# A change to a kernel

A Trainium2 kernel in Tile for eight cores. Each change is traced through the code before it is run; then its result is given, and at the end why.

## The inputs

From the reference program:

~~~python
D_MODEL = 1024
BATCH = 1
SEQ = 256
DEPTH = 2
GRID_W = 64
CTX_LEN = 256
EPS = 1e-6
CONV_CH = 512
CONV_WIDTH = 31
N_HEADS = 8
HEAD_DIM = 64
V_DIM = 2 * HEAD_DIM
QK_W = N_HEADS * 2 * HEAD_DIM
ATTN_W = N_HEADS * V_DIM
Q_BLOCK = 128
ROPE_BASE = 10000.0
POOL_CH = 512
POOL_WINDOWS = (2, 4, 8, 16)
POOL_GROUP = POOL_CH // len(POOL_WINDOWS)
N_BRANCH = 3
D_FF = -(-(8 * D_MODEL) // (3 * 256)) * 256
N_MOD = 6
COL_A = 0
COL_Q = COL_A + 2 * CONV_CH
COL_K = COL_Q + QK_W
COL_V = COL_K + QK_W
COL_P = COL_V + ATTN_W
COL_G = COL_P + POOL_CH
IN_W = COL_G + N_BRANCH * D_MODEL
kernel_name = "hybrid_conv_diffattn_pool_dit_block"
~~~

The reference program's inputs, by name, type and shape, before any split over the cores:

~~~text
x: bfloat16 [1, 256, 1024]
c: bfloat16 [1, 1024]
ctx: bfloat16 [1, 256, 1024]
c_ctx: bfloat16 [1024]
w_mod: bfloat16 [2, 1024, 6144]
b_mod: bfloat16 [2, 6144]
g_pre_mix: bfloat16 [2, 1024]
g_post_mix: bfloat16 [2, 1024]
w_in: bfloat16 [2, 1024, 7680]
b_gate: bfloat16 [2, 3072]
conv_w: bfloat16 [2, 31, 512]
conv_b: bfloat16 [2, 512]
conv_ln_g: bfloat16 [2, 512]
conv_ln_b: bfloat16 [2, 512]
w_conv_out: bfloat16 [2, 512, 1024]
lam_q1: bfloat16 [2, 64]
lam_k1: bfloat16 [2, 64]
lam_q2: bfloat16 [2, 64]
lam_k2: bfloat16 [2, 64]
subln_g: bfloat16 [2, 128]
w_attn_out: bfloat16 [2, 1024, 1024]
w_pool_group: bfloat16 [2, 4, 128, 128]
pool_scale: bfloat16 [2, 512]
w_pool_out: bfloat16 [2, 512, 1024]
w_out: bfloat16 [2, 1024, 1024]
g_pre_ffn: bfloat16 [2, 1024]
g_post_ffn: bfloat16 [2, 1024]
w_ffn_in: bfloat16 [2, 1024, 5632]
w_ffn_out: bfloat16 [2, 2816, 1024]
~~~

## The kernel

This version passes the check below. Parts that the changes do not touch are left out, as marked.

~~~python
import math
import numpy as np
import concourse.bass as bass
import concourse.tile as tile
from concourse import mybir
from concourse.masks import make_identity
BF = mybir.dt.bfloat16
F16 = mybir.dt.float16
F32 = mybir.dt.float32
ACT = mybir.ActivationFunctionType
ALU = mybir.AluOpType
AX = mybir.AxisListType
# ... lines 13 to 17 left out
def _rope_tables():
# ... lines 19 to 23 left out
    for p in range(128):
# ... lines 25 to 27 left out
        sg = -1.0 if j < 16 else 1.0
# ... lines 29 to 46 left out
def kernel(tc, ins, outs):
# ... lines 48 to 54 left out
    es = ExitStack()
    with es:
        es.enter_context(tc.manual_schedule(engines={mybir.EngineType.PE, mybir.EngineType.Activation, mybir.EngineType.DVE}))
# ... lines 58 to 60 left out
        sm = es.enter_context(tc.sbuf_pool(name="sm", bufs=3))
        psp = es.enter_context(tc.psum_pool(name="psp", bufs=8))
        def ps(name, shape=(128, 512), dt=F32):
            return psp.tile(list(shape), dt, name=name, tag="ps")
        def exch(dst, src, pattern, kind, stream, sizes=None):
            with tc.collective(replica_groups=GROUPS, shared_outs=[dst], sems=1, stream=stream) as cc:
                (r,) = cc.sems
                inc = cc.remote_dma_broadcast_einops(dst, src, remote_sem=r, sizes=sizes, **{kind: pattern})
                cc.wait_inc(r, inc, acquire=[dst])
# ... lines 70 to 81 left out
        W = [dict(), dict()]
        def win(l, key, cols):
            n = sum(c[1] for c in cols)
            t = wp.tile([128, 8, n], BF, name=f"w_{key}{l}")
            o = 0
            src = ins["w_in"][l].rearrange("(k p) c -> p k c", p=128)
            for base, n_ in cols:
                ld(t[:, :, o:o + n_], src[:, :, bass.ds(pid * n_ + base, n_)])
                o += n_
            W[l][key] = t
        def wmod_a(l):
            t = wp.tile([128, 8, 256], BF, name=f"wma{l}", tag="wma", bufs=1)
            ld(t[:], ins["w_mod"][l].rearrange("(k p) c -> p k c", p=128)[:, :, bass.ds(pid * 256, 256)])
            W[l]["ma"] = t
        def wmod_b(l):
            t = act.tile([128, 8, 512], BF, name=f"wmb{l}", tag="wmb", bufs=1)
# ... lines 98 to 100 left out
            W[l]["mb"] = t
        def wrest1(l):
            t = wp.tile([128, 4, 128], BF, name=f"w_yc{l}")
            ld(t[:], ins["w_pool_out"][l].rearrange("(g p) c -> p g c", p=128)[:, :, bass.ds(pid * 128, 128)])
            W[l]["yc"] = t
            t = wp.tile([128, 4, 128], BF, name=f"w_pg{l}")
            ld(t[:], ins["w_pool_group"][l].rearrange("g c d -> c g d"))
            W[l]["pg"] = t
            t = wp.tile([128, 4, 128], BF, name=f"w_ya{l}")
            ld(t[:], ins["w_conv_out"][l].rearrange("(q j) c -> q j c", j=4)[:, :, bass.ds(pid * 128, 128)])
            W[l]["ya"] = t
            t = wp.tile([128, 8, 128], BF, name=f"w_yb{l}")
            ld(t[:], ins["w_attn_out"][l].rearrange("(k p) c -> p k c", p=128)[:, :, bass.ds(pid * 128, 128)])
            W[l]["yb"] = t
            t = wp.tile([128, 1024], BF, name=f"w_o{l}")
            ld(t[:], ins["w_out"][l])
            W[l]["o"] = t
        def wffn(l):
            t = wp.tile([128, 2, 8, 352], BF, name=f"w_fi{l}")
            src = ins["w_ffn_in"][l].rearrange("(k p) c -> p k c", p=128)
            for kh in range(2):
                for h in range(2):
                    ld(t[:, h, 4 * kh:4 * kh + 4], src[:, 4 * kh:4 * kh + 4, bass.ds(pid * 352 + 2816 * h, 352)])
            W[l]["fi"] = t
            t = wp.tile([128, 3, 1024], BF, name=f"w_fo{l}")
            ld(t[:, 0:2], ins["w_ffn_out"][l][0:256, :].rearrange("(a p) c -> p a c", p=128))
            ld(t[0:96, 2], ins["w_ffn_out"][l][256:352, :])
            W[l]["fo"] = t
        def wgate(l):
            t = wp.tile([128, 3, 8, 128], BF, name=f"w_g{l}")
            src = ins["w_in"][l].rearrange("(k p) c -> p k c", p=128)
# ... lines 132 to 146 stand in the diff
            cw = ins["conv_w"][l]
            sl(t4[16 * l:16 * l + 15, :].rearrange("j (a c) -> j a c", a=2),
# ... lines 149 to 156 stand in the diff
        win(0, "glu", [(0, 64), (512, 64)])
        band = cst.tile([128, 2, 256], F16, name="band")
        sl(band[:], band_d[bass.ds(pid, 1), :, :, :].rearrange("o p a t -> p (o a) t"))
        lamr = cst.tile([128, 4, 2, 64], BF, name="lamr")
        for i, nm in enumerate(("lam_q1", "lam_k1", "lam_q2", "lam_k2")):
            sl(lamr[:, i], ins[nm][:, :].unsqueeze(0).to_broadcast([128, 2, 64]))
        t3 = cst.tile([64, 128], BF, name="t3")
        for i, nm in enumerate(("g_post_mix", "g_pre_ffn", "g_post_ffn")):
            sl(t3[16 * i:16 * i + 16, :], ins[nm].rearrange("l (k p) -> (l k) p", p=128))
        sl(t3[48:56, :], ins["pool_scale"].rearrange("l (k p) -> (l k) p", p=128))
        sl(t3[56:58, :], ins["subln_g"][:, :])
        sl(t3[58:64, :], ins["b_gate"].rearrange("l (s c) -> (l s) c", s=3)[:, bass.ds(pid * 128, 128)])
        xown_in = {}
        for s, nm in (("x", "x"), ("c", "ctx")):
            xown_in[s] = act.tile([32, 1024], BF, name=f"xown_in_{s}", tag=f"za{s}", bufs=1)
            sl(xown_in[s][:], ins[nm][0][bass.ds(pid * 32, 32), :])
        lnp = cst.tile([128, 2, 2, 4], BF, name="lnp")
        for i, nm in enumerate(("conv_ln_g", "conv_ln_b")):
            sl(lnp[:, i], ins[nm].rearrange("l (q j) -> q l j", j=4))
# ... lines 176 to 179 left out
        wmod_a(1)
        wmod_b(1)
        win(1, "k", [(2048, 128)])
        win(1, "q", [(1024, 128)])
        win(1, "vp", [(3072, 128), (4096, 64)])
        win(1, "glu", [(0, 64), (512, 64)])
# ... lines 186 to 188 left out
        id16 = cst.tile([128, 128], F16, name="id16")
        make_identity(nc, id16[:])
        idb = cst.tile([128, 128], BF, name="idb")
        nc.vector.tensor_copy(idb[:], id16[:])
        id32 = cst.tile([128, 128], F32, name="id32")
        m2 = cst.tile([128, 64], F16, name="m2")
        perm = cst.tile([128, 128], F16, name="perm")
        def more_consts():
            nc.vector.tensor_copy(id32[:], id16[:])
            nc.vector.tensor_add(m2[:], id16[:, 0:64], id16[:, 64:128])
            pv, iv = (t[:].rearrange("p (a b c) -> p a b c", b=2, c=16) for t in (perm, id16))
            for b in range(2):
                nc.vector.tensor_copy(pv[:, :, b], iv[:, :, 1 - b])
        ones = cst.tile([128, 1], BF, name="ones")
# ... lines 203 to 207 left out
        upad = {}
        for s in "xc":
            upad[s] = cst.tile([128, 288], F16, name=f"upad_{s}")
            nc.gpsimd.memset(upad[s][:], 0.0)
        def rsqrt_cols(name, ss, n, scale, parts=128):
# ... lines 213 to 226 left out
        def mod_part(l, keys, stream):
            n = sum(W[l][key].shape[2] // 128 for key in keys)
            pt = ps(f"mod{keys[0]}{l}", (128, n, 2))
            o = 0
            offs = []
            for key in keys:
                nk_ = W[l][key].shape[2] // 128
                for j in range(nk_):
                    for k in range(8):
                        nc.tensor.matmul(pt[:, o + j], W[l][key][:, k, j * 128:(j + 1) * 128], sc[:, :, k], start=k == 0, stop=k == 7)
                offs.append((key, o, nk_))
                o += nk_
            snd = cst.tile([128, n, 2], F32, name=f"ms{keys[0]}{l}")
            nc.vector.tensor_copy(snd[:], pt[:])
            rcv = cst.tile([128, 8, n, 2], F32, name=f"mr{keys[0]}{l}")
            exch(rcv[:], snd[:], "R p j s -> S p R j s", "repeat", stream)
            for key, o_, nk_ in offs:
                modr[key, l] = rcv[:, :, o_:o_ + nk_]
# ... lines 245 to 249 left out
        bgh = cst.tile([128, 6], F32, name="bgh")
        cwT = cst.tile([128, 34], F32, name="cwT")
        lnh = cst.tile([128, 2, 2, 4], F32, name="lnh")
        lam_init = [0.8 - 0.6 * math.exp(-0.3 * l) for l in range(2)]
        nlam = cst.tile([128, 2], F32, name="nlam")
        def vec_first():
            pt = ps("bmTp", (128, 96), BF)
            nc.tensor.transpose(pt[:], t2[:], idb[0:96, 0:96])
            nc.vector.tensor_copy(bmT[:].rearrange("p l g -> p (l g)"), pt[:])
            pt = ps("vTp0", (128, 16), BF)
            nc.tensor.transpose(pt[:], t5[:], idb[0:16, 0:16])
            nc.vector.tensor_copy(vT[:, 0:16], pt[:])
        def vec_conv():
            pt = ps("cwTp", (128, 34), BF)
            nc.tensor.transpose(pt[:], t4[:], idb[0:34, 0:34])
            nc.vector.tensor_copy(cwT[:], pt[:])
        def vec_lam():
# ... lines 267 to 274 left out
            for l in range(2):
                nc.vector.tensor_scalar(out=nlam[:, l:l + 1], in0=nlam[:, l:l + 1], scalar1=-lam_init[l], scalar2=None, op0=ALU.add)
        def vec_rest():
            pt = ps("vTp", (128, 64), BF)
            nc.tensor.transpose(pt[:], t3[:], idb[0:64, 0:64])
            nc.vector.tensor_copy(vT[:, 16:80], pt[:])
            nc.vector.tensor_scalar(out=bgh[:], in0=vT[:, 74:80], scalar1=0.5, scalar2=None, op0=ALU.mult)
# ... lines 282 to 285 left out
        def own(s):
            pt = ps(f"xown_{s}", (128, 8, 32), BF)
            for k in range(8):
                nc.tensor.transpose(pt[:, k], xown_in[s][:, k * 128:(k + 1) * 128], idb[0:32, 0:32])
            xT[s] = cst.tile([128, 8, 32], F32, name=f"xT_{s}")
            nc.scalar.copy(xT[s][:], pt[:])
        D = {}
        PW = {}
        def prep_d(l):
            D[l] = wp.tile([128, 16, 64], F16, name=f"D{l}")
            nc.vector.tensor_tensor(D[l][:], m2[:].unsqueeze(1).to_broadcast([128, 16, 64]),
                                    cwT[:, 16 * l:16 * l + 16].unsqueeze(2).to_broadcast([128, 16, 64]), op=ALU.mult)
        def prep(l):
            pgT = wp.tile([128, 4, 128], BF, name=f"pgT{l}", tag="pgT", bufs=1)
            pt = ps(f"pgTp{l}", (128, 4, 128), BF)
            for g in range(4):
                nc.tensor.transpose(pt[:, g], W[l]["pg"][:, g], idb[:])
            nc.vector.tensor_copy(pgT[:], pt[:])
            ws = wp.tile([128, 4, 128], F16, name=f"wps{l}", tag="wps", bufs=1)
            nc.vector.tensor_tensor(ws[:], W[l]["yc"][:], pscale[:, l].unsqueeze(2).to_broadcast([128, 4, 128]), op=ALU.mult)
            pw = ps(f"pw{l}", (128, 4, 128))
            for g in range(4):
                gt = pgT[:, g].rearrange("p (q j) -> p j q", j=4)
                for j in range(4):
                    nc.tensor.matmul(pw[32 * g:32 * g + 32, j], gt[:, j], ws[:, g], start=True, stop=True,
                                     tile_position=(0, 32 * g))
            PW[l] = wp.tile([128, 4, 128], F16, name=f"PW{l}")
            nc.vector.tensor_copy(PW[l][:], pw[:])
        xhat = {}
        xss = {}
        def norm_a(s):
            ss = sm.tile([128, 2], F32, name=f"ss0{s}", tag="ss0")
            xss[s] = ss
            junk = act.tile([128, 1024], BF, name=f"junk{s}", tag="zn", bufs=1)
            nc.scalar.activation(junk[:], xin[s][:, 0], ACT.Square, accum_out=ss[:, 0:1])
            junk2 = act.tile([128, 1024], BF, name=f"junk2{s}", tag="zt", bufs=1)
            nc.vector.scalar_tensor_tensor(out=junk2[:], in0=xin[s][:, 1], scalar=1.0, in1=xin[s][:, 1], op0=ALU.mult, op1=ALU.mult, accum_out=ss[:, 1:2])
        def norm_b(s):
            r = rsqrt_cols(f"x0{s}", xss[s][:], 2, 1.0 / 1024)
            xhat[s] = act.tile([128, 2, 1024], F16, name=f"xhat{s}", tag=f"rs{s}", bufs=1)
# ... lines 326 to 339 stand in the diff
            nc.vector.tensor_tensor(m[:].rearrange("p (r j) s -> p r j s", j=2), modr["ma", l],
                                    bmT[:, l, 0:16].rearrange("p (r j) -> p r j", j=2).unsqueeze(3).to_broadcast([128, 8, 2, 2]), op=ALU.add)
            A = cst.tile([128, 2, 8], F32, name=f"A1_{l}")
            for i in range(2):
                nc.vector.scalar_tensor_tensor(out=A[:, i], in0=m[:, 8:16, i], scalar=1.0, in1=gain["pm"][:, l], op0=ALU.add, op1=ALU.mult)
            for i, s in enumerate("xc"):
                mod[l, s, "A1"] = A[:, i]
                mod[l, s, "B1"] = m[:, 0:8, i]
        def mod_fin_b(l):
            m = cst.tile([128, 32, 2], F32, name=f"mB{l}")
            nc.vector.tensor_tensor(m[:].rearrange("p (r j) s -> p r j s", j=4), modr["mb", l],
                                    bmT[:, l, 16:48].rearrange("p (r j) -> p r j", j=4).unsqueeze(3).to_broadcast([128, 8, 4, 2]), op=ALU.add)
            V = cst.tile([128, 2, 3, 8], F32, name=f"V{l}")
            for i, s in enumerate("xc"):
                nc.vector.tensor_tensor(V[:, i, 0], m[:, 0:8, i], gain["om"][:, l], op=ALU.mult)
                nc.vector.scalar_tensor_tensor(out=V[:, i, 1], in0=m[:, 16:24, i], scalar=1.0, in1=gain["pf"][:, l], op0=ALU.add, op1=ALU.mult)
                nc.vector.tensor_tensor(V[:, i, 2], m[:, 24:32, i], gain["of"][:, l], op=ALU.mult)
                mod[l, s, "G1"] = V[:, i, 0]
                mod[l, s, "A2"] = V[:, i, 1]
                mod[l, s, "G2"] = V[:, i, 2]
                mod[l, s, "B2"] = m[:, 8:16, i]
        hT = {}
        h0p = {}
        for s in "cx":
            hT[s] = act.tile([128, 8, 256], F16, name=f"h0{s}", tag=f"hT{s}", bufs=1)
            for k2 in range(4):
                pt = ps(f"h0p{s}{k2}", (128, 2, 256), F16)
                h0p[s, k2] = pt
                for kk in range(2):
# ... lines 369 to 374 stand in the diff
                src = h0p[s, k // 2][:, k % 2]
                a_, b_ = mod[0, s, "A1"][:, k:k + 1], mod[0, s, "B1"][:, k:k + 1]
                if k % 2 == 0 and k < 6:
# ... lines 378 to 383 stand in the diff
        gt_ = {}
        CP = {}
        ZA = {}
        OG = {}
        def mm8(dst, w, h):
# ... lines 389 to 416 stand in the diff
                nc.vector.tensor_tensor(sh[:, h], p2[:], rope[:, 1, h], op=ALU.mult)
                nc.vector.tensor_add(dst, qk[:, h], sh[:, h])
        def st_q_ctx(l):
            p = ps(f"qc{l}", (128, 256))
# ... lines 421 to 447 stand in the diff
            st = ps(f"lnst{s}{l}", (128, 2, 2))
            for t in range(2):
                for j in range(4):
                    nc.tensor.matmul(st[:, 0, t:t + 1], CP[s][:, j, t * 128:(t + 1) * 128], ones16[:], start=j == 0, stop=j == 3)
# ... lines 452 to 457 stand in the diff
            nc.vector.scalar_tensor_tensor(out=mu2[:], in0=mu[:], scalar=-512.0, in1=mu[:], op0=ALU.mult, op1=ALU.mult)
            var = sm.tile([128, 2], F32, name=f"var{s}{l}", tag="var")
# ... lines 460 to 537 stand in the diff
            for b in range(4):
                p = ps(f"{nm}p{s}{l}{b}", (128, 2, 256))
                for kk in range(2):
                    mk(2 * b + kk, p[:, kk])
                if b % 2 == 0:
# ... lines 543 to 567 stand in the diff
            for k in range(8):
                nc.tensor.matmul(p, sq[:, k], ones[:], start=k == 0, stop=k == 7)
        def tok_bc(dst, r):
            nc.tensor.matmul(dst, r.to_broadcast([32, 128]), id32[0:32, 0:32], start=True, stop=True)
        def st_sx(name, s):
            sq = act.tile([128, 8, 32], BF, name=f"sqx{name}{s}", tag="sq", bufs=3)
            nc.scalar.activation(sq[:], xT[s][:], ACT.Square)
            p = ps(f"sx{name}{s}", (32, 1))
            colsum(p[:], sq)
            sx[s] = cst.tile([32, 1], F32, name=f"sx{name}{s}")
            nc.vector.tensor_copy(sx[s][:], p[:])
        def st_post(l, s, G, A, B, nm):
            y = ps(f"y{nm}{s}{l}", (128, 8, 32))
            for R in range(8):
                nc.tensor.matmul(y[:].rearrange("p k t -> p (k t)"), id16[:], RS[s][:, R].rearrange("p k t -> p (k t)"), start=R == 0, stop=R == 7)
            sq = act.tile([128, 8, 32], BF, name=f"sqy{nm}{s}{l}", tag="sq", bufs=3)
            nc.scalar.activation(sq[:], y[:], ACT.Square)
# ... lines 585 to 614 stand in the diff
            hT[s] = act.tile([128, 8, 256], F16, name=f"h{nm}{s}{l}", tag=f"hT{s}", bufs=1)
            exch(hT[s][:], snd[:], "R p k t -> S p k (R t)", "repeat", s)
            if (l, nm) != (1, "a"):
                st_sx(f"{nm}{l}", s)
        def st_ffn(l, s):
            a = act.tile([128, 3, 256], F16, name=f"fa{s}{l}", tag=f"fa{s}", bufs=1)
            for c in range(3):
                n = 128 if c < 2 else 96
                p = ps(f"f{s}{l}{c}", (128, 512))
                for h in range(2):
                    mm8(p[0:n, h * 256:(h + 1) * 256], lambda k: W[l]["fi"][:, h, k, c * 128:c * 128 + n], hT[s])
                th = act.tile([128, 256], F16, name=f"fth{s}{l}{c}", tag="fth", bufs=2)
                nc.scalar.activation(th[0:n], p[0:n, 0:256], ACT.Tanh, scale=0.5)
# ... lines 628 to 692 stand in the diff
            for k in range(4):
                nc.tensor.transpose(pt[:, k * 128:(k + 1) * 128], xT["x"][:, 4 * h + k], id32[:])
            if h == 0:
                nc.scalar.copy(snd[:, 0:512], pt[:])
            else:
                nc.vector.tensor_copy(snd[:, 512:1024], pt[:])
        fin = act.tile([128, 2, 1024], BF, name="fin", tag="hTc", bufs=1)
        exch(fin[:], snd[:], "R (t j) c -> S (R t) j c", "repeat", "x", sizes={"j": 2})
        nc.sync.dma_start(out=out[0].rearrange("(q j) c -> q j c", j=2), in_=fin[:])
~~~

## The check

Each version is built for the chip and then run in the instruction-level simulator with its race detector on. The run must end, and the outputs must be finite and agree with the reference within bounds. A version can fail by a data race, a semaphore race, a deadlock, NaN or inf, wrong values, a read of memory that it has not written, or a refusal by the build. The simulator fills memory that was never written with NaN and refuses most reads of bytes that still belong to an earlier tile. Tile gives a tile its slot at its first write; tiles of one tag take their slots in the order in which the code first writes them, while other ready work may be reordered; a deadlock over slots is found when the kernel is built.

## Change 1, to the kernel above

~~~diff
--- before.py
+++ after.py
@@ -132,15 +132,19 @@
             for i in range(3):
                 ld(t[:, i], src[:, :, bass.ds(pid * 128 + 4608 + 1024 * i, 128)])
             W[l]["g"] = t
-        wmod_a(0)
         xin = {}
-        for s, nm in (("c", "ctx"), ("x", "x")):
+        def load_x(s, nm):
             xin[s] = act.tile([128, 2, 1024], BF, name=f"xin_{s}", tag=f"rss{s}", bufs=1)
             nc.scalar.dma_start(out=xin[s][:], in_=ins[nm][0].rearrange("(t p) d -> p t d", p=128))
+        load_x("c", "ctx")
+        wmod_a(0)
+        load_x("x", "x")
+        win(0, "k", [(2048, 128)])
         t2 = cst.tile([96, 128], BF, name="t2")
         sl(t2[:], ins["b_mod"].rearrange("l (g p) -> (l g) p", p=128))
         t5 = cst.tile([16, 128], BF, name="t5")
         sl(t5[:], ins["g_pre_mix"].rearrange("l (k p) -> (l k) p", p=128))
+        win(0, "q", [(1024, 128)])
         t4 = cst.tile([34, 128], BF, name="t4")
         nc.gpsimd.memset(t4[:], 0.0)
         for l in range(2):
@@ -149,8 +153,6 @@
                cw[0:30, bass.ds(pid * 64, 64)].rearrange("(j a) c -> j a c", a=2))
             sl(t4[16 * l + 15:16 * l + 16, 0:64], cw[30:31, bass.ds(pid * 64, 64)])
         sl(t4[32:34, 0:64], ins["conv_b"][:, bass.ds(pid * 64, 64)])
-        win(0, "k", [(2048, 128)])
-        win(0, "q", [(1024, 128)])
         rope = cst.tile([128, 2, 512], F16, name="rope")
         sl(rope[:], rope_d[:, :, :])
         win(0, "vp", [(3072, 128), (4096, 64)])
@@ -326,14 +328,11 @@
             for t in range(2):
                 nc.vector.tensor_scalar(out=xhat[s][:, t], in0=xin[s][:, t], scalar1=r[:, t:t + 1], scalar2=None, op0=ALU.mult)
         norm_a("c")
+        more_consts()
+        norm_b("c")
+        norm_a("x")
         mod_part(0, ("ma",), "m")
-        norm_a("x")
-        norm_b("c")
         norm_b("x")
-        more_consts()
-        vec_first()
-        vec_conv()
-        prep_d(0)
         mod = {}
         def mod_fin_a(l):
             m = cst.tile([128, 16, 2], F32, name=f"mA{l}")
@@ -369,6 +368,7 @@
                     k = 2 * k2 + kk
                     for t in range(2):
                         nc.tensor.transpose(pt[:, kk, t * 128:(t + 1) * 128], xhat[s][:, t, k * 128:(k + 1) * 128], id16[:])
+        vec_first()
         mod_fin_a(0)
         for s in "cx":
             for k in range(8):
@@ -378,6 +378,9 @@
                     nc.scalar.activation(hT[s][:, k], src, ACT.Identity, scale=a_, bias=b_)
                 else:
                     nc.vector.tensor_scalar(out=hT[s][:, k], in0=src, scalar1=a_, scalar2=b_, op0=ALU.mult, op1=ALU.add)
+        def run(g):
+            for _ in g:
+                pass
         kT = {}
         vp = {}
         qT = {}
@@ -389,28 +392,37 @@
             for k in range(8):
                 nc.tensor.matmul(dst, w(k), h[:, k], start=k == 0, stop=k == 7)
         def st_k_ctx(l):
-            kT[l] = act.tile([128, 512], F16, name=f"kT{l}", tag="kT", bufs=2)
-            vp[l] = act.tile([128, 4, 192], F16, name=f"vp{l}", tag="vp", bufs=2)
             p = ps(f"kc{l}", (128, 256))
             mm8(p[:], lambda k: W[l]["k"][:, k], hT["c"])
             nc.scalar.copy(kT[l][:, 0:256], p[:])
-        def st_vp(l, s):
+        def st_vp(l, s, on_act):
             off = 0 if s == "c" else 2
             n = 192 if (l == 0 or s == "x") else 128
             p = ps(f"vp{s}{l}", (128, 2, 192))
             for t in range(2):
                 for k in range(8):
                     nc.tensor.matmul(p[:, t, 0:n], hT[s][:, k, t * 128:(t + 1) * 128], W[l]["vp"][:, k, 0:n], start=k == 0, stop=k == 7)
-            nc.vector.tensor_copy(vp[l][:, off:off + 2, 0:n], p[:, :, 0:n])
-        def st_qk_x(l):
+            if on_act:
+                nc.scalar.copy(vp[l][:, off:off + 2, 0:n], p[:, :, 0:n])
+            else:
+                nc.vector.tensor_copy(vp[l][:, off:off + 2, 0:n], p[:, :, 0:n])
+        for l in range(2):
+            kT[l] = act.tile([128, 512], F16, name=f"kT{l}", tag="kT", bufs=2)
+            vp[l] = act.tile([128, 4, 192], F16, name=f"vp{l}", tag="vp", bufs=2)
+        QK = {}
+        def qk_mm(l):
             qk = act.tile([128, 512], F16, name=f"qk16{l}", tag="zq", bufs=1)
+            QK[l] = qk
+            for key, o in (("q", 0), ("k", 256)):
+                p = ps(f"{key}x{l}", (128, 256))
+                mm8(p[:], lambda k: W[l][key][:, k], hT["x"])
+                nc.scalar.copy(qk[:, o:o + 256], p[:])
+        def qk_rope(l):
+            qk = QK[l]
             sh = act.tile([128, 512], F16, name=f"qksh{l}", tag="bs", bufs=1)
             qT[l, "x"] = act.tile([128, 256], F16, name=f"qTx{l}", tag="qTx", bufs=1)
-            for key, o, dst in (("k", 256, kT[l][:, 256:512]), ("q", 0, qT[l, "x"][:])):
-                p = ps(f"{key}x{l}", (128, 256))
-                mm8(p[:], lambda k: W[l][key][:, k], hT["x"])
+            for key, o, dst in (("q", 0, qT[l, "x"][:]), ("k", 256, kT[l][:, 256:512])):
                 h = slice(o, o + 256)
-                nc.scalar.copy(qk[:, h], p[:])
                 p2 = ps(f"{key}x2{l}", (128, 256))
                 nc.tensor.matmul(p2[:], perm[:], qk[:, h], start=True, stop=True)
                 nc.vector.tensor_tensor(qk[:, h], qk[:, h], rope[:, 0, h], op=ALU.mult)
@@ -421,27 +433,34 @@
             mm8(p[:], lambda k: W[l]["q"][:, k], hT["c"])
             qT[l, "c"] = act.tile([128, 256], F16, name=f"qTc{l}", tag="qTc", bufs=1)
             nc.scalar.mul(qT[l, "c"][:], p[:], 0.125)
-        def st_conv_pool(l, s):
+        GL, CS, PO, P, E, S2 = {}, {}, {}, {}, {}, {}
+        def cv_glu(l, s):
             p = ps(f"glu{s}{l}", (128, 256))
             mm8(p[:], lambda k: W[l]["glu"][:, k], hT[s])
             th = act.tile([64, 256], F16, name=f"gth{s}{l}", tag="gth", bufs=2)
             nc.scalar.activation(th[:], p[64:128, :], ACT.Tanh, scale=0.5)
+            GL[s] = (p, th)
+        def cv_u(l, s):
+            p, th = GL[s]
             u = upad[s]
             nc.vector.scalar_tensor_tensor(out=u[0:64, 15:271], in0=th[:], scalar=1.0, in1=p[0:64, :], op0=ALU.add, op1=ALU.mult)
             nc.scalar.copy(u[64:128, 14:270], u[0:64, 15:271])
-            snd = act.tile([64, 2, 256], F16, name=f"cps{s}{l}", tag=f"cps{s}", bufs=1)
+        def cv_pool(l, s):
+            CS[s] = act.tile([64, 2, 256], F16, name=f"cps{s}{l}", tag=f"cps{s}", bufs=1)
             pp = ps(f"pool{s}{l}", (64, 256))
             off = 0 if s == "c" else 2
             for t in range(2):
                 nc.tensor.matmul(pp[:], vp[l][:, off + t, 128:192], band[:, t], start=t == 0, stop=t == 1)
-            nc.vector.tensor_copy(snd[:, 1], pp[:])
+            nc.vector.tensor_copy(CS[s][:, 1], pp[:])
+        def cv_conv(l, s):
             pc = ps(f"conv{s}{l}", (64, 256))
             for j in range(16):
-                nc.tensor.matmul(pc[:], D[l][:, j], u[:, 2 * j:2 * j + 256], start=j == 0, stop=j == 15)
-            nc.scalar.activation(snd[:, 0], pc[:], ACT.Identity, scale=0.5, bias=cwT[0:64, 32 + l:33 + l])
+                nc.tensor.matmul(pc[:], D[l][:, j], upad[s][:, 2 * j:2 * j + 256], start=j == 0, stop=j == 15)
+            nc.scalar.activation(CS[s][:, 0], pc[:], ACT.Identity, scale=0.5, bias=cwT[0:64, 32 + l:33 + l])
             CP[s] = act.tile([128, 4, 512], F16, name=f"cpr{s}{l}", tag=f"cpr{s}", bufs=1)
-            exch(CP[s][:], snd[:].rearrange("c b f -> c (b f)"), "R (p j) f -> S (R p) j f", "repeat", "cp" + s, sizes={"j": 4})
-        def st_ln(l, s):
+            exch(CP[s][:], CS[s][:].rearrange("c b f -> c (b f)"), "R (p j) f -> S (R p) j f", "repeat", "cp" + s, sizes={"j": 4})
+        LN = {}
+        def ln_stats(l, s):
             z = CP[s][:, :, 0:256]
             zq = act.tile([128, 4, 256], BF, name=f"zq{s}{l}", tag="zq", bufs=1)
             nc.scalar.activation(zq[:], z, ACT.Square)
@@ -452,6 +471,9 @@
             for t in range(2):
                 for j in range(4):
                     nc.tensor.matmul(st[:, 1, t:t + 1], zq[:, j, t * 128:(t + 1) * 128], ones[:], start=j == 0, stop=j == 3)
+            LN[s] = st
+        def ln_r(l, s):
+            st = LN[s]
             mu = sm.tile([128, 2], F32, name=f"mu{s}{l}", tag="mu")
             nc.vector.tensor_scalar(out=mu[:], in0=st[:, 0], scalar1=1.0 / 512, scalar2=None, op0=ALU.mult)
             mu2 = sm.tile([128, 2], F32, name=f"mu2{s}{l}", tag="mu2")
@@ -460,78 +482,93 @@
             nc.vector.tensor_add(var[:], mu2[:], st[:, 1])
             nc.vector.tensor_scalar(out=var[:], in0=var[:], scalar1=0.0, scalar2=None, op0=ALU.max)
             r = rsqrt_cols(f"ln{s}{l}", var[:], 2, 1.0 / 512)
-            mr = sm.tile([128, 2], F32, name=f"mr{s}{l}", tag="mr")
-            nc.vector.tensor_tensor(mr[:], mu[:], r[:], op=ALU.mult)
+            rm = sm.tile([128, 2, 2], F16, name=f"rm{s}{l}", tag="rm")
+            nc.vector.tensor_copy(rm[:, 0], r[:])
+            nc.vector.tensor_tensor(rm[:, 1], mu[:], r[:], op=ALU.mult)
             bc = ps(f"lnb{s}{l}", (128, 2, 256))
             for t in range(2):
-                nc.tensor.matmul(bc[:, 0, t * 128:(t + 1) * 128], r[:, t:t + 1].to_broadcast([128, 128]), id32[:], start=True, stop=True)
-                nc.tensor.matmul(bc[:, 1, t * 128:(t + 1) * 128], mr[:, t:t + 1].to_broadcast([128, 128]), id32[:], start=True, stop=True)
+                for a in range(2):
+                    nc.tensor.matmul(bc[:, a, t * 128:(t + 1) * 128], rm[:, a, t:t + 1].to_broadcast([128, 128]), id16[:], start=True, stop=True)
             bs = act.tile([128, 2, 256], F16, name=f"bs{s}{l}", tag="bs", bufs=1)
             nc.scalar.copy(bs[:], bc[:])
+            LN[s] = bs
+        def ln_apply(l, s):
+            z, bs = CP[s][:, :, 0:256], LN[s]
             zn = act.tile([128, 4, 256], F16, name=f"zn{s}{l}", tag="zn", bufs=1)
+            zt = act.tile([128, 4, 256], F16, name=f"zt{s}{l}", tag="zt", bufs=1)
+            ZA[s] = act.tile([128, 4, 256], F16, name=f"za{s}{l}", tag=f"za{s}", bufs=1)
             nc.vector.tensor_tensor(zn[:], z, bs[:, 0].unsqueeze(1).to_broadcast([128, 4, 256]), op=ALU.mult)
             nc.vector.tensor_tensor(zn[:], zn[:], bs[:, 1].unsqueeze(1).to_broadcast([128, 4, 256]), op=ALU.subtract)
             for j in range(4):
                 nc.vector.tensor_scalar(out=zn[:, j], in0=zn[:, j], scalar1=lnh[:, 0, l, j:j + 1], scalar2=lnh[:, 1, l, j:j + 1], op0=ALU.mult, op1=ALU.add)
-            zt = act.tile([128, 4, 256], F16, name=f"zt{s}{l}", tag="zt", bufs=1)
-            nc.scalar.activation(zt[:], zn[:], ACT.Tanh)
-            ZA[s] = act.tile([128, 4, 256], F16, name=f"za{s}{l}", tag=f"za{s}", bufs=1)
-            nc.vector.scalar_tensor_tensor(out=ZA[s][:], in0=zt[:], scalar=1.0, in1=zn[:], op0=ALU.add, op1=ALU.mult)
-        def st_attn(l, s):
-            T = 512 if s == "x" else 256
-            nk = T // 128
-            po = ps(f"o{s}{l}", (128, 2, 128))
-            P, E, S2 = {}, {}, {}
+                if j % 2:
+                    h = slice(j - 1, j + 1)
+                    nc.scalar.activation(zt[:, h], zn[:, h], ACT.Tanh)
+            for h in (slice(0, 2), slice(2, 4)):
+                nc.vector.scalar_tensor_tensor(out=ZA[s][:, h], in0=zt[:, h], scalar=1.0, in1=zn[:, h], op0=ALU.add, op1=ALU.mult)
+        def nkeys(s):
+            return 512 if s == "x" else 256
+        def at_S(l, s):
+            T = nkeys(s)
+            PO[s] = ps(f"o{s}{l}", (128, 2, 128))
             for qt in range(2):
+                S2[qt] = sm.tile([128, 2], F32, name=f"es{s}{l}{qt}", tag="es")
                 for i in range(2):
                     P[qt, i] = ps(f"S{s}{l}{qt}{i}", (128, T))
                     nc.tensor.matmul(P[qt, i][:], qT[l, s][64 * i:64 * i + 64, qt * 128:(qt + 1) * 128], kT[l][64 * i:64 * i + 64, 0:T], start=True, stop=True)
-            for qt in range(2):
-                S2[qt] = sm.tile([128, 2], F32, name=f"es{s}{l}{qt}", tag="es")
-                for i in range(2):
-                    nm = sm.tile([128, 1], F32, name=f"nm{s}{l}{qt}{i}", tag="nm", bufs=4)
-                    nc.vector.tensor_reduce(out=nm[:], in_=P[qt, i][:], op=ALU.max, axis=AX.X, negate=True)
-                    e = act.tile([128, 512], F16, name=f"E{s}{l}{qt}{i}", tag=f"E{i}", bufs=2)
-                    nc.scalar.activation(e[:, 0:T], P[qt, i][:], ACT.Exp, bias=nm[:], accum_out=S2[qt][:, i:i + 1])
-                    E[qt, i] = e
-            pt, aT = {}, {}
-            for qt in range(2):
-                rc = sm.tile([128, 2], F32, name=f"rc{s}{l}{qt}", tag="rc")
-                nc.vector.reciprocal(rc[:], S2[qt][:])
-                nc.vector.tensor_tensor(rc[:, 1:2], rc[:, 1:2], nlam[:, l:l + 1], op=ALU.mult)
-                e1 = E[qt, 1][:, 0:T]
-                nc.vector.tensor_scalar(out=e1, in0=e1, scalar1=rc[:, 1:2], scalar2=None, op0=ALU.mult)
-                a = act.tile([128, 512], F16, name=f"a{s}{l}{qt}", tag="a", bufs=2)
-                nc.vector.scalar_tensor_tensor(out=a[:, 0:T], in0=E[qt, 0][:, 0:T], scalar=rc[:, 0:1], in1=e1, op0=ALU.mult, op1=ALU.add)
-                pt[qt] = ps(f"aT{s}{l}{qt}", (128, nk, 128), F16)
-                for k in range(nk):
-                    nc.tensor.transpose(pt[qt][:, k], a[:, k * 128:(k + 1) * 128], id16[:])
-                aT[qt] = act.tile([128, 4, 128], F16, name=f"aTs{s}{l}{qt}", tag="aT", bufs=2)
-                nc.scalar.copy(aT[qt][:, 0:nk], pt[qt][:])
-            for qt in range(2):
-                for k in range(nk):
-                    nc.tensor.matmul(po[:, qt], aT[qt][:, k], vp[l][:, k, 0:128], start=k == 0, stop=k == nk - 1)
+        def at_exp(l, s, qt, i):
+            T = nkeys(s)
+            nm = sm.tile([128, 1], F32, name=f"nm{s}{l}{qt}{i}", tag="nm", bufs=4)
+            nc.vector.tensor_reduce(out=nm[:], in_=P[qt, i][:], op=ALU.max, axis=AX.X, negate=True)
+            e = act.tile([128, 512], F16, name=f"E{s}{l}{qt}{i}", tag=f"E{i}", bufs=2)
+            nc.scalar.activation(e[:, 0:T], P[qt, i][:], ACT.Exp, bias=nm[:], accum_out=S2[qt][:, i:i + 1])
+            E[qt, i] = e
+        AM, AT = {}, {}
+        def at_a(l, s, qt):
+            T = nkeys(s)
+            rc = sm.tile([128, 2], F32, name=f"rc{s}{l}{qt}", tag="rc")
+            nc.vector.reciprocal(rc[:], S2[qt][:])
+            nc.vector.tensor_tensor(rc[:, 1:2], rc[:, 1:2], nlam[:, l:l + 1], op=ALU.mult)
+            e1 = E[qt, 1][:, 0:T]
+            nc.vector.tensor_scalar(out=e1, in0=e1, scalar1=rc[:, 1:2], scalar2=None, op0=ALU.mult)
+            AM[qt] = act.tile([128, 512], F16, name=f"a{s}{l}{qt}", tag="a", bufs=2)
+            nc.vector.scalar_tensor_tensor(out=AM[qt][:, 0:T], in0=E[qt, 0][:, 0:T], scalar=rc[:, 0:1], in1=e1, op0=ALU.mult, op1=ALU.add)
+        def at_T(l, s, qt):
+            nk = nkeys(s) // 128
+            pt = ps(f"aT{s}{l}{qt}", (128, nk, 128), F16)
+            for k in range(nk):
+                nc.tensor.transpose(pt[:, k], AM[qt][:, k * 128:(k + 1) * 128], id16[:])
+            AT[qt] = act.tile([128, 4, 128], F16, name=f"aTs{s}{l}{qt}", tag="aT", bufs=2)
+            nc.scalar.copy(AT[qt][:, 0:nk], pt[:])
+        def at_av(l, s, qt):
+            nk = nkeys(s) // 128
+            for k in range(nk):
+                nc.tensor.matmul(PO[s][:, qt], AT[qt][:, k], vp[l][:, k, 0:128], start=k == 0, stop=k == nk - 1)
+        def at_fin(l, s):
+            po = PO[s]
             ss = sm.tile([128, 2], F32, name=f"oss{s}{l}", tag="oss")
             junk = act.tile([128, 128], F32, name=f"oj{s}{l}", tag="oj", bufs=1)
             for qt in range(2):
                 nc.scalar.activation(junk[:], po[:, qt], ACT.Square, accum_out=ss[:, qt:qt + 1])
             r = rsqrt_cols(f"o{s}{l}", ss[:], 2, 1.0 / 128)
             on = act.tile([128, 2, 128], F16, name=f"on{s}{l}", tag="on", bufs=1)
+            for qt in range(2):
+                nc.vector.tensor_scalar(out=on[:, qt], in0=po[:, qt], scalar1=r[:, qt:qt + 1], scalar2=None, op0=ALU.mult)
+            return on
+        def at_send(l, s, on):
             pt = ps(f"oT{s}{l}", (128, 256), F16)
             for qt in range(2):
-                nc.vector.tensor_scalar(out=on[:, qt], in0=po[:, qt], scalar1=r[:, qt:qt + 1], scalar2=None, op0=ALU.mult)
                 nc.tensor.transpose(pt[:, qt * 128:(qt + 1) * 128], on[:, qt], id16[:])
             snd = act.tile([128, 256], F16, name=f"os{s}{l}", tag=f"os{s}", bufs=1)
             nc.scalar.activation(snd[:], pt[:], ACT.Copy, scale=subg[:, l:l + 1])
             OG[s] = act.tile([128, 8, 256], F16, name=f"og{s}{l}", tag=f"og{s}", bufs=1)
             exch(OG[s][:], snd[:], "R p f -> S p R f", "repeat", s)
-        def st_gates(l, s):
-            g = act.tile([128, 3, 256], F16, name=f"g{s}{l}", tag=f"g{s}", bufs=1)
-            for i in range(3):
-                p = ps(f"gp{s}{l}{i}", (128, 256))
-                mm8(p[:], lambda k: W[l]["g"][:, i, k], hT[s])
-                nc.scalar.activation(g[:, i], p[:], ACT.Tanh, scale=0.5, bias=bgh[:, 3 * l + i:3 * l + i + 1])
-            gt_[s] = g
+        def st_gate(l, s, i):
+            if i == 0:
+                gt_[s] = act.tile([128, 3, 256], F16, name=f"g{s}{l}", tag=f"g{s}", bufs=1)
+            p = ps(f"gp{s}{l}{i}", (128, 256))
+            mm8(p[:], lambda k: W[l]["g"][:, i, k], hT[s])
+            nc.scalar.activation(gt_[s][:, i], p[:], ACT.Tanh, scale=0.5, bias=bgh[:, 3 * l + i:3 * l + i + 1])
         RS = {}
         def rs_out(l, s, nm, mk):
             snd = act.tile([128, 8, 256], F16, name=f"{nm}s{s}{l}", tag=f"rss{s}", bufs=1)
@@ -543,25 +580,31 @@
                     nc.scalar.mul(snd[:, 2 * b:2 * b + 2], p[:], 0.5)
                 else:
                     nc.vector.tensor_scalar(out=snd[:, 2 * b:2 * b + 2], in0=p[:], scalar1=0.5, scalar2=None, op0=ALU.mult)
+                if b < 3:
+                    yield
             RS[s] = act.tile([128, 8, 8, 32], F16, name=f"{nm}r{s}{l}", tag=f"rs{s}", bufs=1)
             exch(RS[s][:], snd[:], "R p k (S t) -> S p R k t", "rearrange", s, sizes={"t": 32})
-        def st_merge(l, s):
+        M = {}
+        def merge_a(l, s):
             pa = ps(f"ya{s}{l}", (128, 512))
             for j in range(4):
                 nc.tensor.matmul(pa[:, 0:256], W[l]["ya"][:, j], ZA[s][:, j], start=j == 0, stop=j == 3)
             for j in range(4):
                 nc.tensor.matmul(pa[:, 256:512], PW[l][:, j], CP[s][:, j, 256:512], start=j == 0, stop=j == 3)
-            pb = ps(f"yb{s}{l}", (128, 256))
-            for k in range(8):
-                nc.tensor.matmul(pb[:], W[l]["yb"][:, k], OG[s][:, k], start=k == 0, stop=k == 7)
             g = gt_[s]
             m = act.tile([128, 3, 256], F16, name=f"m{s}{l}", tag=f"m{s}", bufs=1)
             nc.vector.scalar_tensor_tensor(out=m[:, 0], in0=g[:, 0], scalar=1.0, in1=pa[:, 0:256], op0=ALU.add, op1=ALU.mult)
             nc.vector.scalar_tensor_tensor(out=m[:, 2], in0=g[:, 2], scalar=1.0, in1=pa[:, 256:512], op0=ALU.add, op1=ALU.mult)
             nc.vector.tensor_add(m[:, 0], m[:, 0], m[:, 2])
-            nc.vector.scalar_tensor_tensor(out=m[:, 1], in0=g[:, 1], scalar=1.0, in1=pb[:], op0=ALU.add, op1=ALU.mult)
+            M[s] = m
+        def merge_b(l, s):
+            pb = ps(f"yb{s}{l}", (128, 256))
+            for k in range(8):
+                nc.tensor.matmul(pb[:], W[l]["yb"][:, k], OG[s][:, k], start=k == 0, stop=k == 7)
+            m = M[s]
+            nc.vector.scalar_tensor_tensor(out=m[:, 1], in0=gt_[s][:, 1], scalar=1.0, in1=pb[:], op0=ALU.add, op1=ALU.mult)
             nc.vector.tensor_add(m[:, 0], m[:, 0], m[:, 1])
-            rs_out(l, s, "mo", lambda k, d: nc.tensor.matmul(d, W[l]["o"][:, k * 128:(k + 1) * 128], m[:, 0], start=True, stop=True))
+            run(rs_out(l, s, "mo", lambda k, d: nc.tensor.matmul(d, W[l]["o"][:, k * 128:(k + 1) * 128], m[:, 0], start=True, stop=True)))
         def bct(v):
             return v.unsqueeze(2).to_broadcast([128, 8, 32])
         def colsum(p, sq):
@@ -585,30 +628,36 @@
             yg = act.tile([128, 8, 32], F32, name=f"yg{nm}{s}{l}", tag=f"yg{s}", bufs=1)
             nc.vector.tensor_tensor(yg[:], y[:], bct(G), op=ALU.mult)
             p = ps(f"cs{nm}{s}{l}", (32, 4))
+            if A is not None:
+                xy = act.tile([128, 8, 32], BF, name=f"xy{nm}{s}{l}", tag=f"xy{s}", bufs=1)
+                sg = act.tile([128, 8, 32], BF, name=f"sqg{nm}{s}{l}", tag="sq", bufs=3)
+                nc.scalar.activation(sg[:], yg[:], ACT.Square)
+            yield
             colsum(p[:, 0:1], sq)
             r1 = rsqrt_cols(f"y{nm}{s}{l}", p[:, 0:1], 1, 1.0 / 1024, parts=32)
             rb = ps(f"rb{nm}{s}{l}", (128, 2, 32))
-            tok_bc(rb[:, 0], r1[0:32, 0:1])
             if A is not None:
-                sg = act.tile([128, 8, 32], BF, name=f"sqg{nm}{s}{l}", tag="sq", bufs=3)
-                nc.scalar.activation(sg[:], yg[:], ACT.Square)
-                xy = act.tile([128, 8, 32], BF, name=f"xy{nm}{s}{l}", tag=f"xy{s}", bufs=1)
                 nc.vector.scalar_tensor_tensor(out=xy[:], in0=xT[s][:], scalar=2.0, in1=yg[:], op0=ALU.mult, op1=ALU.mult)
                 colsum(p[:, 1:2], xy)
                 colsum(p[:, 2:3], sg)
+                yield
+                tok_bc(rb[:, 0], r1[0:32, 0:1])
                 v = sm.tile([32, 2], F32, name=f"v3{nm}{s}{l}", tag="v3")
                 nc.vector.tensor_copy(v[:, 0:1], p[:, 1:2])
                 nc.vector.scalar_tensor_tensor(out=v[:, 1:2], in0=p[:, 2:3], scalar=r1[0:32, 0:1], in1=v[:, 0:1], op0=ALU.mult, op1=ALU.add)
                 nc.vector.scalar_tensor_tensor(out=v[:, 1:2], in0=v[:, 1:2], scalar=r1[0:32, 0:1], in1=sx[s][:], op0=ALU.mult, op1=ALU.add)
                 nc.vector.tensor_scalar(out=v[:, 1:2], in0=v[:, 1:2], scalar1=0.0, scalar2=None, op0=ALU.max)
                 r2 = rsqrt_cols(f"x{nm}{s}{l}", v[:, 1:2], 1, 1.0 / 1024, parts=32)
-                tok_bc(rb[:, 1], r2[0:32, 0:1])
+            else:
+                tok_bc(rb[:, 0], r1[0:32, 0:1])
             nc.vector.tensor_tensor(yg[:], yg[:], rb[:, 0].unsqueeze(1).to_broadcast([128, 8, 32]), op=ALU.mult)
             nc.vector.tensor_add(xT[s][:], xT[s][:], yg[:])
             if A is None:
                 return
             xa = act.tile([128, 8, 32], F32, name=f"xa{nm}{s}{l}", tag=f"xa{s}", bufs=1)
             nc.vector.tensor_tensor(xa[:], xT[s][:], bct(A), op=ALU.mult)
+            yield
+            tok_bc(rb[:, 1], r2[0:32, 0:1])
             nc.vector.tensor_tensor(xa[:], xa[:], rb[:, 1].unsqueeze(1).to_broadcast([128, 8, 32]), op=ALU.mult)
             snd = act.tile([128, 8, 32], F16, name=f"hs{nm}{s}{l}", tag=f"hs{s}", bufs=1)
             nc.vector.tensor_tensor(snd[:], xa[:], bct(B), op=ALU.add)
@@ -628,65 +677,140 @@
                 gg = act.tile([128, 256], F32, name=f"fg{s}{l}{c}", tag="fg", bufs=2)
                 nc.vector.scalar_tensor_tensor(out=gg[0:n], in0=th[0:n], scalar=1.0, in1=p[0:n, 0:256], op0=ALU.add, op1=ALU.mult)
                 nc.vector.tensor_tensor(a[0:n, c], gg[0:n], p[0:n, 256:512], op=ALU.mult)
+                yield
             def mk(k, d):
                 for c in range(3):
                     n = 128 if c < 2 else 96
                     nc.tensor.matmul(d, W[l]["fo"][0:n, c, k * 128:(k + 1) * 128], a[0:n, c], start=c == 0, stop=c == 2)
-            rs_out(l, s, "fo", mk)
+            yield from rs_out(l, s, "fo", mk)
         def post(l, s, nm):
             if nm == "a":
-                st_post(l, s, mod[l, s, "G1"], mod[l, s, "A2"], mod[l, s, "B2"], "a")
+                return st_post(l, s, mod[l, s, "G1"], mod[l, s, "A2"], mod[l, s, "B2"], "a")
             elif l == 0:
-                st_post(l, s, mod[0, s, "G2"], mod[1, s, "A1"], mod[1, s, "B1"], "b")
-            else:
-                st_post(l, s, mod[1, s, "G2"], None, None, "b")
+                return st_post(l, s, mod[0, s, "G2"], mod[1, s, "A1"], mod[1, s, "B1"], "b")
+            return st_post(l, s, mod[1, s, "G2"], None, None, "b")
+        def step(g, n=1):
+            for _ in range(n):
+                next(g, None)
         st_k_ctx(0)
-        st_qk_x(0)
-        st_vp(0, "c")
-        st_vp(0, "x")
+        qk_mm(0)
+        vec_conv()
+        prep_d(0)
+        st_vp(0, "c", True)
+        qk_rope(0)
+        at_S(0, "x")
+        at_exp(0, "x", 0, 0)
+        at_exp(0, "x", 0, 1)
+        st_vp(0, "x", False)
+        cv_glu(0, "x")
+        at_exp(0, "x", 1, 0)
+        cv_u(0, "x")
+        at_exp(0, "x", 1, 1)
         vec_lam()
-        st_conv_pool(0, "x")
+        cv_glu(0, "c")
+        at_a(0, "x", 0)
+        cv_u(0, "c")
+        cv_pool(0, "x")
+        cv_conv(0, "x")
+        at_T(0, "x", 0)
+        at_a(0, "x", 1)
+        cv_pool(0, "c")
+        cv_conv(0, "c")
+        at_av(0, "x", 0)
+        at_T(0, "x", 1)
+        st_q_ctx(0)
+        at_av(0, "x", 1)
         vec_rest()
+        on = at_fin(0, "x")
+        st_gate(0, "x", 0)
+        st_gate(0, "x", 1)
+        at_send(0, "x", on)
+        at_S(0, "c")
         nc.vector.tensor_scalar(out=lnh[:], in0=lnp[:], scalar1=0.5, scalar2=None, op0=ALU.mult)
-        st_attn(0, "x")
-        st_conv_pool(0, "c")
-        st_q_ctx(0)
-        st_gates(0, "x")
+        for qt in range(2):
+            for i in range(2):
+                at_exp(0, "c", qt, i)
+        st_gate(0, "x", 2)
+        at_a(0, "c", 0)
+        st_gate(0, "c", 0)
+        at_T(0, "c", 0)
+        at_a(0, "c", 1)
+        st_gate(0, "c", 1)
+        at_av(0, "c", 0)
+        at_T(0, "c", 1)
+        ln_stats(0, "x")
+        at_av(0, "c", 1)
+        on = at_fin(0, "c")
+        ln_r(0, "x")
+        st_gate(0, "c", 2)
+        at_send(0, "c", on)
+        ln_apply(0, "x")
+        mod_part(0, ("mb",), "m")
+        prep(0)
+        ln_stats(0, "c")
+        merge_a(0, "x")
+        ln_r(0, "c")
+        merge_b(0, "x")
+        ln_apply(0, "c")
         for s in "xc":
             own(s)
             st_sx("0", s)
-        st_attn(0, "c")
-        st_gates(0, "c")
-        mod_part(0, ("mb",), "m")
-        st_ln(0, "x")
-        prep(0)
-        st_merge(0, "x")
-        st_ln(0, "c")
         mod_fin_b(0)
-        st_merge(0, "c")
-        post(0, "x", "a")
+        merge_a(0, "c")
+        merge_b(0, "c")
+        run(post(0, "x", "a"))
         mod_part(1, ("ma", "mb"), "m")
-        post(0, "c", "a")
-        st_ffn(0, "x")
+        run(post(0, "c", "a"))
+        run(st_ffn(0, "x"))
         mod_fin_a(1)
         mod_fin_b(1)
-        st_ffn(0, "c")
+        fc = st_ffn(0, "c")
+        step(fc, 3)
+        px = post(0, "x", "b")
+        step(px)
+        step(fc, 2)
+        step(px)
+        run(fc)
+        run(px)
         prep_d(1)
         prep(1)
-        post(0, "x", "b")
-        post(0, "c", "b")
+        qk_mm(1)
+        qk_rope(1)
+        st_vp(1, "x", False)
+        cv_glu(1, "x")
+        cv_u(1, "x")
+        cv_pool(1, "x")
+        cv_conv(1, "x")
+        pc = post(0, "c", "b")
+        step(pc)
+        st_gate(1, "x", 0)
+        step(pc)
+        st_gate(1, "x", 1)
+        step(pc)
+        st_gate(1, "x", 2)
+        run(pc)
         st_k_ctx(1)
-        st_qk_x(1)
-        st_vp(1, "x")
-        st_vp(1, "c")
-        st_conv_pool(1, "x")
-        st_attn(1, "x")
-        st_gates(1, "x")
-        st_ln(1, "x")
-        st_merge(1, "x")
-        post(1, "x", "a")
-        st_ffn(1, "x")
-        post(1, "x", "b")
+        at_S(1, "x")
+        st_vp(1, "c", True)
+        for qt in range(2):
+            for i in range(2):
+                at_exp(1, "x", qt, i)
+        ln_stats(1, "x")
+        at_a(1, "x", 0)
+        at_T(1, "x", 0)
+        at_a(1, "x", 1)
+        at_av(1, "x", 0)
+        at_T(1, "x", 1)
+        at_av(1, "x", 1)
+        ln_r(1, "x")
+        on = at_fin(1, "x")
+        at_send(1, "x", on)
+        ln_apply(1, "x")
+        merge_a(1, "x")
+        merge_b(1, "x")
+        run(post(1, "x", "a"))
+        run(st_ffn(1, "x"))
+        run(post(1, "x", "b"))
         snd = act.tile([32, 1024], BF, name="osnd", tag="zt", bufs=1)
         for h in range(2):
             pt = ps(f"fin{h}", (32, 512))
~~~

### Trace

1. Hunks in order.
   - Load hunk: `load_x("c")`, `wmod_a(0)`, `load_x("x")`, and the `win(0, "k")` and `win(0, "q")` loads move earlier. Tags `rssc`, `rssx`, `wma`.
   - Norm hunk: `more_consts`, `norm_b("c")`, `norm_a("x")`, `mod_part` reordered. `vec_first`, `vec_conv`, `prep_d(0)` leave this place.
   - `vec_first()` comes back after the `h0p` transposes and before `mod_fin_a(0)`. PSUM tag `ps`.
   - `run` added. `kT`/`vp` are created in a loop before use; `st_vp` gains `on_act`; `st_qk_x` splits into `qk_mm` and `qk_rope`, tags `zq`, `bs`, `qTx`.
   - Conv/pool splits into `cv_*`; layer norm into `ln_*`, with a new F16 tile `rm` and `id16` for the broadcast.
   - Attention splits into `at_*`; gates into `st_gate`; `merge_a`/`merge_b`; `rs_out`, `st_post`, `st_ffn` become generators.
   - The driver is rewritten, interleaving these parts.

2. Loads. `xin[s]` is filled by `nc.scalar.dma_start` before `norm_a` reads it. `W[0]["k"]` and `W[0]["q"]` keep their names and their slices, so `mm8` in `qk_mm` finds the same shapes. `t4` is still memset before its `sl` loads. Only arrival times change here.

3. Norm order. `norm_a("c")` writes `xss["c"]`, and `norm_b("c")` reads it. `norm_a("x")` then writes a second `ss0` tile (bufs 3) and reuses `zn` and `zt` (one buffer each). The c junk tiles have no later reader, so their slots free as soon as the Square and the DVE product end. `xhat` is written by `norm_b` for both streams before the transposes. `more_consts` reads only `id16`, written above it. This part holds.

4. PSUM slots at the transposes. The pool is `psp = ... tc.psum_pool(name="psp", bufs=8)`, and every `ps(...)` uses `tag="ps"`. The Trainium skill's PSUM page gives 8 banks of 2 KiB per partition, so 8 slots of a bank each fill the memory.
   - `mod_part(0, ("ma",), "m")` takes one slot for `modma0`. Its only reader is `nc.vector.tensor_copy(snd[:], pt[:])`, so it comes back.
   - The loop `for s in "cx"` / `for k2 in range(4)` then takes one tile per trip: `h0pc0` (first), `h0pc1`, ..., `h0px0` (fifth), ..., `h0px3` (eighth). Each is (128, 2, 256) F16, 1024 bytes, rounded up to one bank. Two do not share a bank.
   - After the eighth trip all 8 slots belong to `h0p` tiles.

5. Who releases an `h0p` slot? The only readers are `src = h0p[s, k // 2][:, k % 2]` in the later loop: `nc.scalar.activation(hT[s][:, k], src, ..., scale=a_, bias=b_)` and the `tensor_scalar` twin. Trip `s="c", k=0` reads `h0pc0` with `mod[0, "c", "A1"]` and `mod[0, "c", "B1"]`. These are `A[:, i]` and `m[:, 0:8, i]`, written inside `mod_fin_a(0)`.

6. What does `mod_fin_a(0)` wait for? Its first instruction is `nc.vector.tensor_tensor(m[:]..., modr["ma", l], bmT[:, l, 0:16]..., op=ALU.add)`. It reads `bmT`. The printed writer is in `vec_first`: `nc.vector.tensor_copy(bmT[:]..., pt[:])`, with `pt = ps("bmTp", (128, 96), BF)` filled by `nc.tensor.transpose(pt[:], t2[:], ...)`. So `bmTp` needs a slot before `m` exists.

7. Can `bmTp` find one? In the new order `vec_first()` stands after the whole transpose loop and before `mod_fin_a(0)`, so `bmTp` is the ninth tile of the tag. Its slot must come from an `h0p` tile. The chain is:
   - transpose into `bmTp` waits for the release of some `h0p` tile;
   - that release waits for an `hT` write reading it;
   - that write waits for `A1` and `B1`, hence `m`;
   - `m` waits for `bmT`, which waits for the copy out of `bmTp`.
   The chain closes on itself.

8. Might order escape it? Could `bmTp` be written before the last `h0p` tile? Tiles of a tag get slots in the order in which the code first writes them, and PE is under `manual_schedule`, so its transposes keep code order: sixteen per stream, then `t2`. On DVE the `bmT` copy also precedes `m`, and on ACT the `hT` write only waits. Before the change `vec_first()` preceded the `h0p` loop; its two tiles were copied out and freed first, leaving 8 slots. That protection is exactly what moved. `vTp0` would need a tenth tile as well.

9. Remaining places, briefly.
   - `kT`/`vp`: two `tile()` calls per tag with bufs 2; first writes are `kT[0]` in `st_k_ctx(0)` and `vp[0]` in `st_vp(0, "c", True)`, ahead of their reads. Layer 1 writes `kT[1]` by `qk_rope(1)` before `at_S(1, "x")`.
   - `prep_d(0)` follows `vec_conv()`, so `cwT` exists; `m2` exists from `more_consts`.
   - `rm` F16 against `id16` F16 in the broadcast matmul matches dtypes, and the output stays fp32 in PSUM.
   - `at_S(0, "x")` takes `ox0` plus four `S` tiles, 5 named slots. `ox0` is first written only in `at_av`, so it takes its slot there. The four `S` tiles then share with `vpx0` and `glux0`, 6 in all, and at most one more until `at_exp` drains them. No second cycle appears there.
   - Generators: `step(fc, 3)`, `step(px)`, then `run` finish each one; `run(rs_out(...))` in `merge_b` executes its body, and `yield from` does so in `st_ffn`.

10. Weighing. The cycle of step 7 is certain on every schedule: nine live tiles in a tag of eight slots, where the ninth must be consumed before any of the eight can be. It is met at the head of the kernel, before any attention code, and slot allocation happens while the kernel is built, so the build should report a deadlock. No other place gave a fault that would come first. The forecast is a deadlock over the PSUM slots.

Verdict before the run: it deadlocks (chance of passing: 3 in 100).

### Result

The version deadlocked.

~~~text
concourse.bass_interp.DeadlockException: Deadlock detected!
Tile bmTp_358 (needed by I-359, InstMatmult from kernel.py::259) is waiting for a slot of tag 'ps' of pool 'psp' (bufs=8); all of that tag's slots are held by h0pc0_317, h0pc1_322, h0pc2_327, h0pc3_332, h0px0_338, h0px1_343, h0px2_348, h0px3_353.
Tile wmb1_193 (needed by I-194, InstDMACopy from kernel.py::74) is waiting for a slot of tag 'wmb' of pool 'act' (bufs=1); all of that tag's slots are held by wmb0_170.
If the tiles on a line above must be live at the same time, raise bufs= for their tag or give some of them another tag.
Core 0, ins I-195, InstDMACopy from kernel.py::74 deadlocked waiting for instruction I-194, InstDMACopy from kernel.py::74 to start in instruction I-195
Core 0, ins I-197, InstDMACopy from kernel.py::74 deadlocked waiting for instruction I-195, InstDMACopy from kernel.py::74 to start in instruction I-197
Core 0, ins I-204, InstDMACopy from kernel.py::74 deadlocked waiting for instruction I-202, InstDMACopy from kernels/tile_own_718cf570
~~~

## Trying a fix

Step 7's cycle is the message's `psp` line: `bmTp_358`, I-359, bufs=8, eight `h0p` holders. `vec_first()` must precede them. The same slip, unreported: `ln_apply(0, "x")` needs tag `zax`, held by `xown_in_x` until `own`, behind `merge_a` on PE. The `wmb1_193` line follows; the core list is cut.

~~~diff
--- before.py
+++ after.py
@@ -358,4 +358,5 @@
                 mod[l, s, "G2"] = V[:, i, 2]
                 mod[l, s, "B2"] = m[:, 8:16, i]
+        vec_first()
         hT = {}
         h0p = {}
@@ -369,5 +370,4 @@
                     for t in range(2):
                         nc.tensor.transpose(pt[:, kk, t * 128:(t + 1) * 128], xhat[s][:, t, k * 128:(k + 1) * 128], id16[:])
-        vec_first()
         mod_fin_a(0)
         for s in "cx":
@@ -745,4 +745,7 @@
         st_gate(0, "c", 2)
         at_send(0, "c", on)
+        for s in "xc":
+            own(s)
+            st_sx("0", s)
         ln_apply(0, "x")
         mod_part(0, ("mb",), "m")
@@ -753,7 +756,4 @@
         merge_b(0, "x")
         ln_apply(0, "c")
-        for s in "xc":
-            own(s)
-            st_sx("0", s)
         mod_fin_b(0)
         merge_a(0, "c")
~~~

`bmTp` and `vTp0` are copied out before the eight `h0p` tiles fill the pool, and both `xown_in` tiles get their last read before `ZA` takes their slots. No tile is added; later PSUM users stay below eight live. Other one-buffer tags, such as `zq`, `bs`, `zn`, `hTx`, end each use before the next first write. What remains is left-out lines and the collectives, so a pass is likely. Chance of passing: 83 in 100.

The patched version passed the check.

The run confirms that both moves together pass the check; the patched version was not run on a chip. It cures the fault: the slots are now freed before they are asked for. It does not prove the move of `own` and `st_sx`, which no run tested alone; the `zax` cycle rests on the printed code. Given up are the late places of `vec_first()` and of `own` with `st_sx`; the rest of the new order stays. By the printed code, `vec_first()` between the "c" and "x" transposes would also find free slots, but no run tried it.

## Why change 1 failed

The deciding rule, from the code and the message, is that the ninth tile of an eight-slot tag cannot be what the release of the other eight depends on. In the passing kernel `vec_first()` ran before the loop, and its two tiles were freed. The same rule holds for a one-buffer tag: the first kernel called `own` before `st_ln`, so `xown_in` had its last read before `ZA` was written.

On a chip. The build stops while the instructions are being ordered, so no program exists and nothing reaches a chip.

The trace in hindsight. Steps 4 to 7 decided it, and they hold. The recount agrees: 2 x 256 x 2 = 1024 bytes a tile, and sixteen transposes a stream. Step 9 did not examine `own`, so it missed the `zax` cycle; that is an omission, and no run shows the cycle by itself, since the patched version mends both places at once. The result settles the doubt of step 8: no reordering freed a slot for `bmTp`. The tile for `bmT` itself is made in unprinted lines, but the chain does not turn on them.

To carry over. When a reordering moves a helper that itself needs slots of a tag past a loop that fills them, list what each held tile's release depends on and check that enough of those tiles can be released without the helper. Check one-buffer tags shared by an early input and a later result in the same way, against the fixed PE order.
